# A change to a kernel

A Trainium2 kernel in Tile. Each change is traced through the code before it is run; then its result is given, and at the end why.

## The inputs

From the reference program:

~~~python
D_MODEL = 1024
BATCH = 1
SEQ = 2048
DEPTH = 1
CHUNK = 64
GMLP_BLOCK = 128
SB_QBLOCK = 128
MIX_WIDTH = D_MODEL
WIDTH_A = MIX_WIDTH // 2
WIDTH_B = MIX_WIDTH - WIDTH_A
HEAD_DIM = 64
HEADS_A = WIDTH_A // HEAD_DIM
HEADS_B = WIDTH_B // HEAD_DIM
IN_WIDTH = 3 * WIDTH_A + 4 * WIDTH_B
DEEPNORM_ALPHA = (2 * DEPTH) ** 0.25
DEEPNORM_BETA = (8 * DEPTH) ** -0.25
LN_EPS = 1e-5
kernel_name = "hybrid_gmlp_stickbreaking_deepnorm_adaln"
_first_inputs = setup_inputs
_narrow_inputs = setup_inputs
_drawn_inputs = setup_inputs
def setup_inputs(seed: int = 0) -> dict:
    key = jax.random.key(seed)
    ks = jax.random.split(key, 12)
    f32 = jnp.float32
    x = jax.random.normal(ks[0], (BATCH, SEQ, D_MODEL), f32)
    c = jax.random.normal(ks[1], (BATCH, D_MODEL), f32)
    w_ada = jax.random.normal(ks[2], (DEPTH, D_MODEL, 3 * D_MODEL), f32) * (0.1 * D_MODEL ** -0.5)
    b_ada = jax.random.normal(ks[3], (DEPTH, 3 * D_MODEL), f32) * 0.02
    w_in = jax.random.normal(ks[4], (DEPTH, D_MODEL, IN_WIDTH), f32) * D_MODEL ** -0.5
    ln_v_g = 1.0 + 0.02 * jax.random.normal(ks[5], (DEPTH, WIDTH_A), f32)
    ln_v_b = 0.02 * jax.random.normal(ks[6], (DEPTH, WIDTH_A), f32)
    w_spatial = jax.random.normal(ks[7], (DEPTH, HEADS_A, GMLP_BLOCK, GMLP_BLOCK), f32) * GMLP_BLOCK ** -0.5
    b_spatial = 1.0 + 0.02 * jax.random.normal(ks[8], (DEPTH, HEADS_A, GMLP_BLOCK), f32)
    w_out = jax.random.normal(ks[9], (DEPTH, MIX_WIDTH, D_MODEL), f32) * (MIX_WIDTH ** -0.5 * DEEPNORM_BETA)
    ln_g = 1.0 + 0.02 * jax.random.normal(ks[10], (DEPTH, D_MODEL), f32)
    ln_b = 0.02 * jax.random.normal(ks[11], (DEPTH, D_MODEL), f32)
    return {"x": x, "c": c, "w_ada": w_ada, "b_ada": b_ada, "w_in": w_in,
            "ln_v_g": ln_v_g, "ln_v_b": ln_v_b, "w_spatial": w_spatial, "b_spatial": b_spatial,
            "w_out": w_out, "ln_g": ln_g, "ln_b": ln_b}
def setup_inputs(seed=0):
    import zlib
    import numpy as np
    out = dict(_first_inputs(seed))
    spreads = {}
    factors = {'b_ada': 4.771,
     'ln_v_g': 8.0,
     'ln_v_b': 8.0,
     'b_spatial': 8.0,
     'ln_g': 2.923,
     'ln_b': 2.83}
    for name, (base, spread) in spreads.items():
        noise = np.random.default_rng([zlib.crc32(name.encode()), seed]).standard_normal(out[name].shape)
        drawn = base * np.exp(spread * noise) if base else spread * noise
        out[name] = __import__('jax').numpy.asarray(drawn.astype(out[name].dtype))
    for name, factor in factors.items():
        out[name] = (out[name] * factor).astype(out[name].dtype)
    return out
def setup_inputs(seed=0):
    out = dict(_narrow_inputs(seed))
    wider = {'ln_v_g': 6.09, 'ln_v_b': 5.61, 'b_spatial': 5.46, 'ln_g': 3.28, 'ln_b': 3.29}
    for name, times in wider.items():
        mean = out[name].mean()
        out[name] = (mean + times * (out[name] - mean)).astype(out[name].dtype)
    return out
def setup_inputs(seed=0):
    import zlib
    import numpy as np
    out = dict(_drawn_inputs(seed))
    spreads = {}
    factors = {}
    for name, (base, spread) in spreads.items():
        noise = np.random.default_rng([zlib.crc32(name.encode()), seed]).standard_normal(out[name].shape)
        drawn = base * np.exp(spread * noise) if base else spread * noise
        out[name] = __import__('jax').numpy.asarray(drawn.astype(out[name].dtype))
    for name, factor in factors.items():
        out[name] = (out[name] * factor).astype(out[name].dtype)
    return out
~~~

## The kernel

This version passes the check below.

~~~python
import math
from contextlib import ExitStack
import concourse.bass as bass
import concourse.tile as tile
from concourse import mybir
from concourse.masks import make_identity
from concourse._compat import with_exitstack
F32 = mybir.dt.float32
F32R = mybir.dt.float32r
AF = mybir.ActivationFunctionType
ALU = mybir.AluOpType
PSUM = bass.MemoryType.PSUM
DRAM = bass.MemoryType.DRAM
P = 128
D = 1024
S = 2048
NB = D // P
CH = 512
NC = S // CH
H = 8
HD = 64
WA = 512
EPS = 1e-5
ALPHA = 2.0 ** 0.25
GC2 = 1.0 / 0.044715
GSC = 2.0 * math.sqrt(2.0 / math.pi) * 0.044715
ZSC = 1.0 / math.sqrt(HD)
G_U, G_VA, G_ZA, G_Q, G_K, G_VB, G_ZB = range(7)
@with_exitstack
def layer_kernel(ctx: ExitStack, tc: tile.TileContext, x, c, w_ada, b_ada, w_in, ln_v_g, ln_v_b,
                 w_spatial, b_spatial, w_out, ln_g, ln_b, out):
    nc = tc.nc
    x = x[0]
    c = c[0]
    w_ada = w_ada[0]
    b_ada = b_ada[0]
    w_in = w_in[0]
    w_out = w_out[0]
    out = out[0]
    const = ctx.enter_context(tc.tile_pool(name="const", bufs=1))
    dram = ctx.enter_context(tc.tile_pool(name="dram", bufs=1, space=DRAM))
    k_d = [dram.tile([2, H, HD, CH], F32, name=f"k_d{i}") for i in range(NC)]
    q_d = [dram.tile([2, H, HD, CH], F32, name=f"q_d{i}") for i in range(NC)]
    v_d = [dram.tile([H, 4, P, P], F32, name=f"v_d{i}") for i in range(NC)]
    zb_d = [dram.tile([4, P, CH], F32, name=f"zb_d{i}") for i in range(NC)]
    ht_d = [dram.tile([NB, P, 2, CH], F32, name=f"ht_d{i}") for i in range(NC)]
    gm_d = [dram.tile([P, 4, WA], F32, name=f"gm_d{i}") for i in range(NC)]
    ma_d = [dram.tile([P, 2, 4, CH], F32, name=f"ma_d{i}") for i in range(NC)]
    mb_d = [dram.tile([P, 2, 4, CH], F32, name=f"mb_d{i}") for i in range(NC)]
    wo_d = dram.tile([2, 4, P, 2, 2, 512], F32, name="wo_d")
    gate_d = dram.tile([1, D], F32, name="gate_d")
    store = nc.gpsimd
    def split(hi, lo, src, eng=None, sub=None):
        if eng == "act":
            nc.scalar.copy(hi, src)
        else:
            nc.vector.tensor_copy(hi, src)
        (sub or nc.vector).tensor_tensor(lo, src, hi.bitcast(F32), op=ALU.subtract)
    mhalf = const.tile([P, 1], F32, name="mhalf")
    nc.vector.memset(mhalf, -0.5)
    def rstd(dst, var):
        nc.gpsimd.tensor_scalar(dst, var, EPS, None, op0=ALU.add)
        nc.gpsimd.tensor_tensor(dst, dst, mhalf, op=ALU.pow)
    const.tile([P, 24], F32, name="pad_left")
    ident = const.tile([P, P], F32, name="ident")
    make_identity(nc, ident)
    ones = const.tile([P, P], F32, name="ones")
    nc.vector.memset(ones, 1.0)
    zero = const.tile([P, 1], F32, name="zero")
    nc.vector.memset(zero, 0.0)
    least = const.tile([P, CH], F32, name="least")
    nc.gpsimd.memset(least, 0.0)
    nc.gpsimd.affine_select(least[:, CH - P:CH], least[:, CH - P:CH], pattern=[[-1, P]], compare_op=ALU.is_gt, fill=1.0,
                            base=0, channel_multiplier=1)
    cb = const.tile([3 * NB, P], F32, name="cb")
    nc.scalar.dma_start(cb[0:NB], c.rearrange("(b p) -> b p", p=P))
    nc.scalar.dma_start(cb[NB:3 * NB], b_ada[0:2 * D].rearrange("(b p) -> b p", p=P))
    mod_t = const.tile([P, 2 * NB], F32, name="mod_t")
    vend = const.tile([HD, H, 4 * NC], F32, name="vend")
    warm = const.tile([P, 1], F32, name="warm")
    nc.scalar.activation(warm, zero, AF.Sigmoid)
    right = ctx.enter_context(tc.tile_pool(name="right", bufs=1, side="right"))
    ps = ctx.enter_context(tc.tile_pool(name="ps", bufs=1, space=PSUM))
    def pad_right():
        right.tile([P, 56], F32, tag="pad", bufs=1, name="pad_right")
    def w4(nm, shape=(P, 2, 512), dt=F32R):
        return right.tile(list(shape), dt, tag="w", bufs=16, name=nm)
    def raw4(nm, shape=(P, 2, 512)):
        return right.tile(list(shape), F32, tag="raw", bufs=3, name=nm)
    def ht4(nm, shape=(P, 2, CH), dt=F32R):
        return right.tile(list(shape), dt, tag="ht", bufs=8, name=nm)
    def r2(nm, dt=F32, shape=(P, 512)):
        return right.tile(list(shape), dt, tag="t2", bufs=10, name=nm)
    def pj(nm, shape=(P, 512)):
        return ps.tile(list(shape), F32, tag="pj", bufs=2, name=nm)
    def tr(nm, shape=(P, 512)):
        return ps.tile(list(shape), F32, tag="tr", bufs=3, name=nm)
    def zt(nm):
        return ps.tile([P, 2, CH], F32, tag="z", bufs=1, name=nm)
    def load_w(g, b2, nm):
        raw = raw4(f"raw_{nm}_{b2}")
        nc.sync.dma_start(raw, w_in[b2 * 256:(b2 + 1) * 256, g * 512:(g + 1) * 512]
                          .rearrange("(b p) n -> p b n", p=P))
        return raw
    def room(ws, b2, nm):
        ws.append((w4(f"wh_{nm}_{b2}"), w4(f"wl_{nm}_{b2}")))
        return ws[-1]
    def quarter(ws, g, b2, nm):
        return (load_w(g, b2, nm),) + room(ws, b2, nm)
    def split_steps(ws, g, nm, ahead=1):
        raws = [load_w(g, b2, nm) for b2 in range(ahead)]
        yield
        for b2 in range(4):
            if ahead == 1 and b2 < 3:
                raws.append(load_w(g, b2 + 1, nm))
            split(*room(ws, b2, nm), raws[b2], "act")
            if ahead > 1 and b2 + ahead < 4:
                raws.append(load_w(g, b2 + ahead, nm))
            yield
    def load_ht(ci, nm):
        hts = []
        for b in range(NB):
            ht = ht4(f"ht_{nm}_{ci}_{b}")
            nc.sync.dma_start(ht.bitcast(F32), ht_d[ci][b])
            hts.append(ht)
        return hts
    def mm3(acc, hts, ws, b, m, chan):
        sl = slice(m * P, (m + 1) * P)
        wh, wl = ws[b // 2][0][:, b % 2, :], ws[b // 2][1][:, b % 2, :]
        hh, hl = hts[b][:, 0, :], hts[b][:, 1, :]
        if chan:
            trip = ((wh[:, sl], hh), (wl[:, sl], hh), (wh[:, sl], hl))
        else:
            trip = ((hh[:, sl], wh), (hh[:, sl], wl), (hl[:, sl], wh))
        for i, (l_, r_) in enumerate(trip):
            nc.tensor.matmul(acc, l_, r_, start=(b == 0 and i == 0), stop=(b == NB - 1 and i == 2))
    def project(hts, tiles, nm, first=False, last=False):
        groups = [tiles[0:2]] if first else [[t] for t in tiles[0:2]]
        groups += [[t] for t in tiles[2:-2]]
        groups += [tiles[-2:]] if last else [[t] for t in tiles[-2:]]
        for group in groups:
            accs = [pj(f"{nm}_{t[1]}_{t[2]}_{i}") for i, t in enumerate(group)]
            for b in range(NB + 2 * (len(group) - 1)):
                for i, (acc, (ws, m, chan, put)) in enumerate(zip(accs, group)):
                    if 0 <= b - 2 * i < NB:
                        mm3(acc, hts, ws, b - 2 * i, m, chan)
                        yield 648
                    if b - 2 * i == NB - 1:
                        put(acc)
    def silu(dst, src):
        nc.scalar.activation(dst, src, AF.Sigmoid)
        nc.vector.tensor_tensor(dst, src, dst, op=ALU.mult)
    def gelu(t, dst, src):
        nc.scalar.copy(dst, src)
        nc.scalar.activation(t, dst, AF.Square)
        nc.vector.scalar_tensor_tensor(t, t, GC2, dst, op0=ALU.add, op1=ALU.mult)
        nc.scalar.activation(t, t, AF.Sigmoid, scale=GSC)
        nc.vector.tensor_tensor(dst, dst, t, op=ALU.mult)
    def store_heads(t2, eng, dst, src, nm):
        hi, lo = t2(f"eh_{nm}", F32R), t2(f"el_{nm}", F32R)
        split(hi, lo, src, "act")
        for i, e in enumerate((hi, lo)):
            eng.dma_start(dst[i], e.bitcast(F32))
    def run(gen):
        for _ in gen:
            pass
    def prep_out():
        def load(b):
            raw = raw4(f"woraw_{b}", (P, D))
            nc.sync.dma_start(raw, w_out[b * P:(b + 1) * P, :])
            return raw
        gate = raw4("gate_all", (P, D))
        nc.sync.dma_start(gate, gate_d.broadcast_to([P, D]))
        raws = [load(0), load(1)]
        yield
        for b in range(NB):
            raw = raws[b]
            nc.vector.tensor_tensor(raw, raw, gate, op=ALU.mult)
            for i in range(2):
                cs = slice(i * 512, (i + 1) * 512)
                hi, lo = r2(f"woh_{b}_{i}", F32R), r2(f"wol_{b}_{i}", F32R)
                split(hi, lo, raw[:, cs], "act")
                store.dma_start(wo_d[i, b // 2][:, b % 2, 0, :], hi.bitcast(F32))
                store.dma_start(wo_d[i, b // 2][:, b % 2, 1, :], lo.bitcast(F32))
            if b + 2 < NB:
                raws.append(load(b + 2))
            yield
    kept = [None]
    def qz_chunk(ci, hts, w_q, w_z):
        def put_q(m, acc):
            store_heads(r2, store, q_d[ci].rearrange("two (m h) d s -> two m (h d) s", h=2)[:, m], acc, f"q{ci}_{m}")
        def put_z(m, acc):
            sg = r2(f"sz_{ci}_{m}")
            silu(sg, acc)
            store.dma_start(zb_d[ci][m], sg)
        tiles = [(w_q, m, True, lambda acc, m=m: put_q(m, acc)) for m in range(4)]
        tiles += [(w_z, m, True, lambda acc, m=m: put_z(m, acc)) for m in range(4)]
        yield from project(hts, tiles, f"pqz_{ci}", ci > 0, 0 < ci < NC - 1)
    with ExitStack() as sa:
        pa = sa.enter_context(tc.tile_pool(name="pa", bufs=1))
        def p2(nm, dt=F32):
            return pa.tile([P, CH], dt, tag="t2a", bufs=8, name=nm)
        vrow = pa.tile([4 * NC, 576], F32, name="vrow")
        nc.vector.memset(vrow[:, 512:576], 0.0)
        cb_ps = tr("cb_ps", (P, 3 * NB))
        nc.tensor.transpose(cb_ps, cb, ident[0:3 * NB, 0:3 * NB])
        cb_t = const.tile([P, 3 * NB], F32, name="cb_t")
        nc.vector.tensor_copy(cb_t, cb_ps)
        c_t, bada_t = cb_t[:, 0:NB], cb_t[:, NB:3 * NB]
        def hta(nm, shape=(P, 2, CH), dt=F32R):
            return pa.tile(list(shape), dt, tag="hta", bufs=8, name=nm)
        def load_x(ci, b2):
            xt = pa.tile([P, 4, 256], F32, tag="xt", bufs=4, name=f"xt_{ci}_{b2}")
            nc.sync.dma_start(xt, x[ci * CH:(ci + 1) * CH, b2 * 256:(b2 + 1) * 256]
                              .rearrange("(t p) n -> p t n", p=P))
            return xt
        def turn_x(ci, b, xt):
            tp = tr(f"xT_{ci}_{b}")
            for t in range(4):
                nc.tensor.transpose(tp[:, t * P:(t + 1) * P], xt[:, t, (b % 2) * P:(b % 2 + 1) * P], ident)
            return tp
        def hidden(ci, b, tp):
            hf = p2(f"hf_{ci}_{b}")
            nc.scalar.activation(hf, tp, AF.Identity, bias=mod_t[:, b:b + 1], scale=mod_t[:, NB + b:NB + b + 1])
            return hf, ht4(f"hta_{ci}_{b}") if ci % 2 else hta(f"hta_{ci}_{b}")
        def modulate(ci, b, tp):
            hf, ht = hidden(ci, b, tp)
            split(ht[:, 0, :], ht[:, 1, :], hf)
            if ci < NC - 1:
                nc.gpsimd.dma_start(ht_d[ci][b], ht.bitcast(F32))
            return ht
        def load_ada(b0, nb):
            rows = 4 // nb
            wts = []
            for r in range(NB // rows):
                wt = hta(f"wada_{b0}_{r}", (P, rows, 2, nb * P), F32)
                for i in range(2):
                    nc.sync.dma_start(wt[:, :, i, :], w_ada[r * rows * P:(r + 1) * rows * P,
                                                            i * D + b0 * P:i * D + (b0 + nb) * P]
                                      .rearrange("(b p) n -> p b n", p=P))
                wts += [wt[:, i] for i in range(rows)]
            return wts
        def modulation(b0, nb, wts):
            macc = p2(f"macc_{b0}")[:, 0:2 * nb * P].rearrange("p (two n) -> p two n", two=2)
            yield macc
            for b, wt in enumerate(wts):
                if b == 0:
                    nc.vector.tensor_scalar(macc, wt, c_t[:, b:b + 1], None, op0=ALU.mult)
                else:
                    nc.vector.scalar_tensor_tensor(macc, wt, c_t[:, b:b + 1], macc, op0=ALU.mult, op1=ALU.add)
                yield
        def modulation_sum(b0, nb, macc):
            mod_ps = ps.tile([P, 2 * nb], F32, tag="tr", bufs=3, name=f"mod_ps_{b0}")
            for i in range(2):
                for j in range(nb):
                    nc.tensor.matmul(mod_ps[:, i * nb + j:i * nb + j + 1], macc[:, i, j * P:(j + 1) * P],
                                     ones[:, 0:1], start=True, stop=True)
            return mod_ps
        def modulation_put(b0, nb, mod_ps):
            for i in range(2):
                cs = slice(i * NB + b0, i * NB + b0 + nb)
                nc.vector.scalar_tensor_tensor(mod_t[:, cs], mod_ps[:, i * nb:(i + 1) * nb], float(i), bada_t[:, cs],
                                               op0=ALU.add, op1=ALU.add)
        def make_gate():
            gacc = raw4("gacc", (P, D))
            def load(b):
                wt = raw4(f"wgate_{b}", (P, D))
                nc.sync.dma_start(wt, w_ada[b * P:(b + 1) * P, 2 * D:3 * D])
                return wt
            nxt = load(0)
            yield 0
            for b in range(NB):
                wt, nxt = nxt, load(b + 1) if b < NB - 1 else None
                yield 0
                if b == 0:
                    nc.vector.tensor_scalar(gacc, wt, c_t[:, 0:1], None, op0=ALU.mult)
                else:
                    nc.vector.scalar_tensor_tensor(gacc, wt, c_t[:, b:b + 1], gacc, op0=ALU.mult, op1=ALU.add)
            gate = raw4("gate", (P, D))
            bg = raw4("bgate", (P, D))
            nc.sync.dma_start(bg, b_ada[2 * D:3 * D].unsqueeze(0).broadcast_to([P, D]))
            yield 0
            for i in range(2):
                cs = slice(i * 512, (i + 1) * 512)
                gp = pj(f"gp_{i}")
                nc.tensor.matmul(gp, ones, gacc[:, cs], start=True, stop=True)
                nc.vector.scalar_tensor_tensor(gate[:, cs], gp, 1.0, bg[:, cs], op0=ALU.add, op1=ALU.add)
                yield 0
            nc.gpsimd.dma_start(gate_d, gate[0:1, :])
        def put_k(ci, m, acc):
            store_heads(p2, nc.gpsimd, k_d[ci].rearrange("two (m h) d s -> two m (h d) s", h=2)[:, m], acc, f"k{ci}_{m}")
        vraw, vstep = {}, []
        def put_v(ci, m, acc):
            b = 4 * ci + m
            vraw[b] = r2(f"vr_{b}")
            nc.scalar.copy(vraw[b], acc)
            nc.gpsimd.dma_start(vrow[b:b + 1, 0:512], vraw[b][P - 1:P, :])
            if b < 4 * NC - 1:
                shift_v(b + 1)
            if b == 0:
                shift_v(0)
        def shift_v(b):
            vs = r2(f"vsh_{b}")
            nc.gpsimd.dma_start(vs[1:P, :], vraw[b][0:P - 1, :])
            if b:
                nc.gpsimd.dma_start(vs[0:1, :], vraw[b - 1][P - 1:P, :])
            else:
                nc.gpsimd.memset(vs[0:1, :], 0.0)
            vstep.append((b, vs))
        def step_v(left):
            while len(vstep) > left:
                b, vs = vstep.pop(0)
                vt = pa.tile([P, H, 2, HD], F32R, tag="vt", bufs=2, name=f"vt_{b}")
                nc.vector.tensor_tensor(vs, vs, vraw.pop(b), op=ALU.subtract)
                split(vt[:, :, 0, :], vt[:, :, 1, :], vs.rearrange("p (h d) -> p h d", d=HD), "act")
                nc.gpsimd.dma_start(v_d[b // 4][:, b % 4].rearrange("h p e -> p h e"),
                                    vt.bitcast(F32).rearrange("p h two d -> p h (two d)"))
        def put_vend():
            tp = tr("vendT", (P, H, 4 * NC))
            for h in range(H):
                nc.tensor.transpose(tp[:, h, :], vrow[:, h * HD:h * HD + P], ident[0:4 * NC, 0:4 * NC])
            nc.scalar.copy(vend, tp[0:HD])
        w_k, w_v = [], []
        ET = mybir.EngineType
        with tc.manual_schedule(engines={ET.PE, ET.SP, ET.DVE, ET.Activation}):
            zacc = zt("acc0")
            accs = [(pj("pk_0_0"), w_k, 0, True), (pj("pk_0_1"), w_k, 1, True), (tr("pk_0_2"), w_k, 2, True),
                    (ps.tile([P, 512], F32, tag="pv", bufs=1, name="pk_0_3"), w_k, 3, True),
                    (zacc[:, 0, :], w_v, 3, False), (zacc[:, 1, :], w_v, 2, False)]
            hts = []
            pending = []
            def main(n):
                for b, (acc, ws, m, chan) in pending[0:n]:
                    mm3(acc, hts, ws, b, m, chan)
                del pending[0:n]
            def advance(k=None):
                while k is None or k > 0:
                    if next(msteps, 0) == 0:
                        return
                    k = None if k is None else k - 1
            def high(raw, hi, lo):
                nc.scalar.copy(hi, raw)
            def low(raw, hi, lo, eng):
                eng.tensor_tensor(lo, raw, hi.bitcast(F32), op=ALU.subtract)
            parts = ((0, 1), (1, 1), (2, 2), (4, 2), (6, 2))
            xts = []
            wts = load_ada(*parts[0])
            xts.append(load_x(NC - 1, 0))
            rk = quarter(w_k, G_K, 0, "k")
            rv = None
            msteps = modulation(*parts[0], wts)
            macc = next(msteps)
            advance()
            for n, (b0, nb) in enumerate(parts):
                tps = [turn_x(NC - 1, b0, xts[b0 // 2])]
                mod_ps = modulation_sum(b0, nb, macc)
                main(1)
                fresh = b0 % 2 == 0
                rk0 = rk
                if n < len(parts) - 1:
                    b1, nb1 = parts[n + 1]
                    wts = load_ada(b1, nb1)
                    if n == 0:
                        rv = quarter(w_v, G_VB, 0, "v")
                    msteps = modulation(b1, nb1, wts)
                    macc = next(msteps)
                rv0 = rv
                if fresh:
                    high(*rk0)
                modulation_put(b0, nb, mod_ps)
                if nb == 2:
                    tps.append(turn_x(NC - 1, b0 + 1, xts[b0 // 2]))
                if fresh:
                    low(*rk0, nc.vector)
                hs = []
                for i in range(nb):
                    hs.append(hidden(NC - 1, b0 + i, tps[i]))
                    nc.scalar.copy(hs[i][1][:, 0, :], hs[i][0])
                if fresh:
                    high(*rv0)
                    low(*rv0, nc.gpsimd)
                advance(3)
                for i in range(nb):
                    hf, ht = hs[i]
                    nc.vector.tensor_tensor(ht[:, 1, :], hf, ht[:, 0, :].bitcast(F32), op=ALU.subtract)
                    hts.append(ht)
                    if i < nb - 1:
                        advance(1)
                if n < len(parts) - 1 and b1 % 2 == 0:
                    xts.append(load_x(NC - 1, b1 // 2))
                    rk = quarter(w_k, G_K, b1 // 2, "k")
                    rv = quarter(w_v, G_VB, b1 // 2, "v")
                advance()
                main(len(pending))
                pending += [(b, a) for b in range(b0, b0 + nb) for a in accs]
                main(len(pending) - 6)
            main(len(pending))
        with tc.manual_schedule(engines={ET.PE, ET.SP, ET.DVE, ET.Activation}):
            xnext = [load_x(NC - 2, b2) for b2 in range(NB // 2)]
            for m in range(4):
                put_k(NC - 1, m, accs[m][0])
            for m in range(2):
                put_v(NC - 1, 3 - m, accs[4 + m][0])
            nxt, ht0 = [], hts
            gate_steps = make_gate()
            for ci in range(NC - 1, -1, -1):
                first = ci == NC - 1
                steps = [] if first else [(w_k, m, True) for m in range(4)]
                steps += [(w_v, m, False) for m in range(1 if first else 3, -1, -1)]
                atoms = len(steps) * NB
                due = [atoms - 1 - (NB - 1 - b) * (2 if first else 3) for b in range(NB)]
                xt = xnext if first else [load_x(ci - 1, b2) for b2 in range(NB // 2)] if ci else []
                if ci == NC - 2:
                    for b in range(NB):
                        nc.sync.dma_start(ht_d[NC - 1][b], ht0[b].bitcast(F32))
                for n, (ws, m, tr_) in enumerate(steps):
                    acc = pj(f"pkv_{ci}_{n}")
                    for b in range(NB):
                        mm3(acc, hts, ws, b, m, tr_)
                        while ci and len(nxt) < NB and due[len(nxt)] <= n * NB + b:
                            bb = len(nxt)
                            nxt.append(modulate(ci - 1, bb, turn_x(ci - 1, bb, xt[bb // 2])))
                    (put_k if tr_ else put_v)(ci, m, acc)
                    step_v(3 if not tr_ else 3 - n)
                    if ci < 2:
                        next(gate_steps, None)
                    if ci == 0 and n == 2:
                        w_q = []
                        w_steps = split_steps(w_q, G_Q, "q")
                    if ci == 0 and n >= 2:
                        next(w_steps, None)
                if ci:
                    hts, nxt = nxt, []
            run(gate_steps)
            run(w_steps)
            w_z = []
            w_steps = split_steps(w_z, G_ZB, "z", 2)
            for i, _ in enumerate(qz_chunk(0, hts, w_q, w_z)):
                if i in (3, 9, 17):
                    step_v(2 - (3, 9, 17).index(i))
                if i == 24:
                    put_vend()
                if i in (0, 8, 12, 20, 25):
                    next(w_steps, None)
                if i == 16:
                    hq = load_ht(1, "qz")
    pad_right()
    at = ctx.enter_context(tc.tile_pool(name="at", bufs=1))
    waiting = []
    def later(ns, gen):
        waiting.append([ns, gen])
    def gmlp_v():
        w_va = []
        run(split_steps(w_va, G_VA, "va"))
        ws = [w4(f"ws_{i}", (P, H, P)) for i in range(2)]
        ws_raw = raw4("ws_raw", (P, H, P))
        nc.sync.dma_start(ws_raw, w_spatial[0].rearrange("h i j -> i h j"))
        ws_f = raw4("ws_f", (P, H, P))
        for g in range(2):
            tp = tr(f"wsT_{g}")
            for i in range(4):
                nc.tensor.transpose(tp[:, i * P:(i + 1) * P], ws_raw[:, 4 * g + i, :], ident)
            nc.scalar.copy(ws_f[:, 4 * g:4 * g + 4, :], tp.rearrange("p (a b) -> p a b", b=P))
            yield 900
        nc.vector.memset(ws_f[64:128, :, 0:64], 0.0)
        split(ws[0], ws[1], ws_f)
        bs_t = const.tile([P, H], F32, name="bs_t")
        bs_raw = const.tile([H, P], F32, name="bs_raw")
        nc.sync.dma_start(bs_raw, b_spatial[0])
        tp = tr("bsT", (P, H))
        nc.tensor.transpose(tp, bs_raw, ident[0:H, 0:H])
        nc.vector.tensor_copy(bs_t, tp)
        yield 60
        lvgb = raw4("lvgb", (P, 2, WA))
        nc.sync.dma_start(lvgb[:, 0, :], ln_v_g.broadcast_to([P, WA]))
        nc.sync.dma_start(lvgb[:, 1, :], ln_v_b.broadcast_to([P, WA]))
        for ci in range(NC - 1, -1, -1):
            if ci < NC - 1:
                kept[0] = load_ht(ci, "va")
            hts = kept[0]
            vs = [(w4(f"vh_{ci}_{i}", (P, 4, WA // 2)), w4(f"vl_{ci}_{i}", (P, 4, WA // 2))) for i in range(2)]
            def put_v(t, acc):
                gv = r2(f"gv_{ci}_{t}")
                gelu(r2(f"gt_{ci}_{t}"), gv, acc)
                st = const.tile([P, 6], F32, tag="st6", bufs=2, name=f"st_{ci}_{t}")
                nc.vector.bn_stats(st, gv)
                mv = const.tile([P, 2], F32, tag="mv", bufs=2, name=f"mv_{ci}_{t}")
                nc.vector.bn_aggr(mv, st)
                rs = const.tile([P, 1], F32, tag="rs", bufs=2, name=f"rs_{ci}_{t}")
                rstd(rs, mv[:, 1:2])
                nc.vector.scalar_tensor_tensor(gv, gv, mv[:, 0:1], lvgb[:, 0, :], op0=ALU.subtract, op1=ALU.mult)
                nc.vector.scalar_tensor_tensor(gv, gv, rs, lvgb[:, 1, :], op0=ALU.mult, op1=ALU.add)
                for i, (vh, vl) in enumerate(vs):
                    split(vh[:, t, :], vl[:, t, :], gv[:, i * 256:(i + 1) * 256], "act", nc.gpsimd)
            za_steps = split_steps(w_za, G_ZA, "za")
            for i, ns in enumerate(project(hts, [(w_va, t, False, lambda acc, t=t: put_v(t, acc)) for t in range(4)],
                                           f"pva_{ci}", ci < NC - 1, ci > 0)):
                yield ns
                if ci == 0 and i in (17, 23, 25, 27, 29):
                    next(za_steps)
            for hp in range(H // 2):
                later(8300 + 2000 * hp, mix(ci, hp, vs[hp // 2], ws, bs_t))
    def mix(ci, hp, vs, ws, bs_t):
        mp = tr(f"mp_{ci}_{hp}", (P, 2, 4, HD))
        mx = r2(f"mx_{ci}_{hp}", F32, (P, 4, P))
        for i in range(2):
            h = 2 * hp + i
            cs = slice(h % 4 * HD, (h % 4 + 1) * HD)
            nc.tensor.matmul(mp[:, i], ws[0][:, h, :], vs[0][:, :, cs], start=True, stop=False)
            nc.tensor.matmul(mp[:, i], ws[1][:, h, :], vs[0][:, :, cs], start=False, stop=False)
            nc.tensor.matmul(mp[:, i], ws[0][:, h, :], vs[1][:, :, cs], start=False, stop=True)
        for i in range(2):
            h = 2 * hp + i
            nc.scalar.activation(mx[:, :, i * HD:(i + 1) * HD], mp[:, i], AF.Identity, bias=bs_t[:, h:h + 1])
        store.dma_start(gm_d[ci][:, :, hp * P:(hp + 1) * P], mx)
        yield 660
    def gmlp_uz():
        w_u = []
        u_steps, wo_steps = split_steps(w_u, G_U, "u"), prep_out()
        for ci in range(NC):
            hts = load_ht(ci, "uz") if ci else kept[0]
            mxs, sgs, loaded = {}, {}, {}
            def load_mx(t):
                loaded[t] = r2(f"mxl_{ci}_{t}")
                nc.sync.dma_start(loaded[t], gm_d[ci][:, t, :])
            if ci:
                load_mx(0)
            def put_u(t, acc):
                if t not in loaded:
                    load_mx(t)
                mx = loaded[t]
                if t < 3:
                    load_mx(t + 1)
                gu = r2(f"gu_{ci}_{t}")
                gelu(r2(f"gtu_{ci}_{t}"), gu, acc)
                if t in sgs:
                    nc.vector.tensor_tensor(gu, gu, sgs[t], op=ALU.mult)
                nc.vector.tensor_tensor(mx, mx, gu, op=ALU.mult)
                if t in sgs:
                    later(8000, turn_a(ci, t, mx))
                else:
                    mxs[t] = mx
            def put_za(t, acc):
                sg = r2(f"sga_{ci}_{t}")
                silu(sg, acc)
                if t not in mxs:
                    sgs[t] = sg
                    return
                nc.vector.tensor_tensor(mxs[t], mxs[t], sg, op=ALU.mult)
                later(8000, turn_a(ci, t, mxs[t]))
            u = [(w_u, t, False, lambda acc, t=t: put_u(t, acc)) for t in range(4)]
            za = [(w_za, t, False, lambda acc, t=t: put_za(t, acc)) for t in range(4)]
            tiles = za + u if ci == 0 else u + za if ci == NC - 1 else u[0:2] + za[0:2] + u[2:4] + za[2:4]
            for i, ns in enumerate(project(hts, tiles, f"puz_{ci}", ci > 0, ci < NC - 1)):
                yield ns
                if ci == 0 and i in (6, 8, 18, 25, 28):
                    next(u_steps)
                if ci == 0 and i == 36 or ci and i % 16 == 9:
                    next(wo_steps, None)
    def turn_a(ci, t, mx):
        tp = tr(f"oT_{ci}_{t}", (P, 4, P))
        for m in range(4):
            nc.tensor.transpose(tp[:, m, :], mx[:, m * P:(m + 1) * P], ident)
        oh, ol = r2(f"oh_{ci}_{t}", F32R, (P, 4, P)), r2(f"ol_{ci}_{t}", F32R, (P, 4, P))
        split(oh, ol, tp, "act")
        for i, o_ in enumerate((oh, ol)):
            store.dma_start(ma_d[ci][:, i, :, t * P:(t + 1) * P], o_.bitcast(F32))
        yield 448
    wo, w_za, lgb = [], [], []
    def out_chunk(ci):
        def load_wo(js):
            for j in js:
                w = w4(f"wo_{j}")
                nc.sync.dma_start(w.bitcast(F32), wo_d[j // 8, j % 8 // 2][:, j % 2])
                wo.append(w)
        mts, xrs, sts, early = {}, {}, {}, {}
        def load(t):
            for i in range(2):
                mt = ht4(f"mt_{ci}_{t}_{i}", (P, NB, P))
                nb = 3 if ci == NC - 1 else 4
                for j, src, k in ((0, ma_d, 4), (1, mb_d, nb)):
                    nc.sync.dma_start(mt[:, 4 * j:4 * j + k, :].bitcast(F32), src[ci][:, i, 0:k, t * P:(t + 1) * P])
                mts[t, i] = mt
            xrs[t] = raw4(f"xr_{ci}_{t}", (P, D))
            store.dma_start(xrs[t], x[ci * CH + t * P:ci * CH + (t + 1) * P, :])
            sts[t] = const.tile([P, 2, 6], F32, tag="st12", bufs=4, name=f"ost_{ci}_{t}")
            if not lgb and t == 2:
                for i, v in enumerate((ln_g, ln_b)):
                    w = ht4(f"lgb_{i}", (P, D), F32)
                    nc.sync.dma_start(w, v.broadcast_to([P, D]))
                    lgb.append(w)
        def part(t, c2, acc, blocks):
            for b in blocks:
                w = wo[8 * c2 + b]
                ms = [last[t // 2][i][:, t * P:(t + 1) * P] if ci == NC - 1 and b == NB - 1 else mts[t, i][:, b, :]
                      for i in range(2)]
                for i, (l_, r_) in enumerate(((0, 0), (0, 1), (1, 0))):
                    nc.tensor.matmul(acc, ms[l_], w[:, r_, :], start=(b == 0 and i == 0),
                                     stop=(b == NB - 1 and i == 2))
                yield 648
        def half(t, c2):
            acc, b0 = early.get((ci, t, c2)), NB - 1
            if acc is None:
                acc, b0 = pj(f"po_{ci}_{t}_{c2}"), 0
            cs = slice(c2 * 512, (c2 + 1) * 512)
            yield from part(t, c2, acc, range(b0, NB))
            nc.vector.scalar_tensor_tensor(xrs[t][:, cs], xrs[t][:, cs], ALPHA, acc, op0=ALU.mult, op1=ALU.add)
            nc.vector.bn_stats(sts[t][:, c2, :], xrs[t][:, cs])
        def norm(t):
            xr = xrs[t]
            mv = const.tile([P, 2], F32, tag="mv", bufs=2, name=f"omv_{ci}_{t}")
            nc.vector.bn_aggr(mv, sts[t])
            rs = const.tile([P, 1], F32, tag="rs", bufs=2, name=f"ors_{ci}_{t}")
            rstd(rs, mv[:, 1:2])
            rows = slice(ci * CH + t * P, ci * CH + (t + 1) * P)
            if ci < NC - 1 or t < 2:
                nb = const.tile([P, 1], F32, tag="nb", bufs=2, name=f"onb_{ci}_{t}")
                nc.vector.scalar_tensor_tensor(nb, mv[:, 0:1], -1.0, rs, op0=ALU.mult, op1=ALU.mult)
                nc.scalar.activation(xr, xr, AF.Identity, bias=nb, scale=rs)
                nc.vector.tensor_tensor(xr, xr, lgb[0], op=ALU.mult)
                nc.vector.tensor_tensor(xr, xr, lgb[1], op=ALU.add)
                (nc.sync if ci == NC - 1 else store).dma_start(out[rows, :], xr)
                return
            for cs in (slice(0, 512), slice(512, D)):
                nc.vector.scalar_tensor_tensor(xr[:, cs], xr[:, cs], mv[:, 0:1], lgb[0][:, cs],
                                               op0=ALU.subtract, op1=ALU.mult)
                nc.vector.scalar_tensor_tensor(xr[:, cs], xr[:, cs], rs, lgb[1][:, cs], op0=ALU.mult, op1=ALU.add)
                nc.sync.dma_start(out[rows, cs], xr[:, cs])
        order = [(t, c2) for t in range(4) for c2 in range(2)]
        if ci == 0:
            load_wo(range(NB))
            for t in range(3):
                load(t)
            load_wo(range(NB, 2 * NB))
            order = [(t, c2) for c2 in range(2) for t in range(3)] + order[6:]
        if ci == NC - 1:
            assert len(stored) == 3
        for t, c2 in order:
            if ci == NC - 1 and c2 == 0 and t % 2 == 0:
                assert len(stored) == 3
                load(t)
                for i in range(2):
                    early[ci, t, i] = acc = pj(f"po_{ci}_{t}_{i}")
                    yield from part(t, i, acc, range(NB - 1))
                while len(last) <= t // 2 or slot[0] <= last[t // 2][2]:
                    yield None
            if not c2 and t not in xrs:
                load(t)
            yield from half(t, c2)
            if c2:
                norm(t)
    def a2(nm, dt=F32):
        return at.tile([P, CH], dt, tag="t2", bufs=6, name=nm)
    class Head:
        def __init__(self, ci, h):
            self.k, self.v = {}, {}
            for s_ in range(ci, -1, -1):
                self.k[s_] = at.tile([P, CH], F32R, tag="ks", bufs=6, name=f"ks_{ci}_{h}_{s_}")
                for i in range(2):
                    nc.sync.dma_start(self.k[s_][i * HD:(i + 1) * HD].bitcast(F32), k_d[s_][i, h])
                if s_ == ci:
                    self.q = at.tile([P, 2, CH], F32R, tag="qt", bufs=2, name=f"qt_{ci}_{h}")
                    for i in range(2):
                        nc.sync.dma_start(self.q[i * HD:(i + 1) * HD].bitcast(F32), q_d[ci][:, h].rearrange("two d s -> d two s"))
                self.v[s_] = at.tile([P, 4, P], F32R, tag="vs", bufs=6, name=f"vs_{ci}_{h}_{s_}")
                nc.sync.dma_start(self.v[s_].bitcast(F32), v_d[s_][h].rearrange("b p e -> p b e"))
    heads, outs, zbs, last, stored = {}, {}, {}, [], []
    slot = [0]
    class Unit:
        def __init__(self, ci, h, g, s_, prev):
            self.ci, self.h, self.g, self.s, self.prev = ci, h, g, s_, prev
            self.nm = f"{ci}_{h}_{g}_{s_}"
            self.diag = s_ == ci
            self.wid = [P * (2 * g + 1), P * (2 * g + 2)] if self.diag else [CH, CH]
            self.size = sum(self.wid)
            self.rng = [(slice(j, j + 1), self.wid[j]) for j in range(2)] if self.diag else [(slice(0, 2), CH)]
            self.nkb = self.wid[1] // P
            self.j0 = [0 if (kb + 1) * P <= self.wid[0] else 1 for kb in range(self.nkb)]
        def load(self):
            if self.g == 0 and self.diag:
                heads[self.ci, self.h] = Head(self.ci, self.h)
            if self.g == 1 and self.diag and self.h % 2 == 1:
                m = self.h // 2
                zbs[self.ci, m] = a2(f"zb_{self.ci}_{m}")
                nc.sync.dma_start(zbs[self.ci, m], zb_d[self.ci][m])
        def scores(self):
            hd = heads[self.ci, self.h]
            z = zt(f"z_{self.nm}")
            for j in range(2):
                qs = slice((2 * self.g + j) * P, (2 * self.g + j + 1) * P)
                w_ = self.wid[j]
                nc.tensor.matmul(z[:, j, 0:w_], hd.q[:, 0, qs], hd.k[self.s][:, 0:w_], start=True, stop=False)
                nc.tensor.matmul(z[:, j, 0:w_], hd.q[:, 1, qs], hd.k[self.s][:, 0:w_], start=False, stop=True)
            self.kp = at.tile([P, 2, CH], F32, tag="kp", bufs=3, name=f"kp_{self.nm}")
            for js, w_ in self.rng:
                nc.scalar.activation(self.kp[:, js, 0:w_], z[:, js, 0:w_], AF.Sigmoid, scale=-ZSC)
        def remains(self):
            kp = self.kp
            for j in range(2):
                w_ = self.wid[j]
                keep = kp[:, j, 0:w_][:, ::-1]
                if self.diag:
                    nc.vector.tensor_tensor_scan(keep, keep, least[:, CH - w_:CH][:, ::-1], 1.0, op0=ALU.mult, op1=ALU.max)
                else:
                    nc.vector.tensor_tensor_scan(keep, keep, zero.broadcast_to([P, w_]), self.prev.kp[:, j, 0:1],
                                                 op0=ALU.mult, op1=ALU.add)
        def turn(self, k2):
            if k2 == 0:
                self.wt = [at.tile([P, 4, 256], F32R, tag=tag, bufs=2, name=f"{tag}_{self.nm}") for tag in ("wth", "wtl")]
            if 2 * k2 >= self.nkb:
                return
            tp = tr(f"tr_{self.nm}_{k2}", (P, 2, 256))
            for e in range(2):
                kb = 2 * k2 + e
                for j in range(self.j0[kb], 2):
                    nc.tensor.transpose(tp[:, e, j * P:(j + 1) * P], self.kp[:, j, kb * P:(kb + 1) * P], ident)
            hi, lo = (w[:, 2 * k2:2 * k2 + 2, :] for w in self.wt)
            if self.j0[2 * k2 + 1] == 0:
                split(hi, lo, tp, "act")
            else:
                split(hi[:, 0], lo[:, 0], tp[:, 0], "act")
                split(hi[:, 1, P:256], lo[:, 1, P:256], tp[:, 1, P:256], "act")
        def values(self):
            ci, h, g = self.ci, self.h, self.g
            hd = heads[ci, h]
            if self.diag:
                self.pv = ps.tile([P, 256], F32, tag="pv", bufs=1, name=f"pv_{ci}_{h}_{g}")
            else:
                self.pv = self.prev.pv
            for kb in range(self.nkb):
                cs = slice(self.j0[kb] * P, 256)
                nc.tensor.matmul(self.pv[:, cs], hd.v[self.s][:, kb, :], self.wt[0][:, kb, cs],
                                 start=self.diag and kb == 0, stop=False)
                nc.tensor.matmul(self.pv[:, cs], hd.v[self.s][:, kb, :], self.wt[1][:, kb, cs],
                                 start=False, stop=self.s == 0 and kb == self.nkb - 1)
            if self.s > 0:
                return
            m = h // 2
            if h % 2 == 0 and g == 0:
                outs[ci, m] = a2(f"ot_{ci}_{m}")
            o_t = outs[ci, m]
            hv = at.tile([HD, 256], F32, tag="hv", bufs=2, name=f"hv_{ci}_{h}_{g}")
            r0 = HD * (h % 2)
            with tc.high_priority():
                for j in range(2):
                    b = 4 * ci + 2 * g + j
                    nc.scalar.activation(hv[:, j * P:(j + 1) * P], self.pv[0:HD, j * P:(j + 1) * P], AF.Identity,
                                         bias=vend[:, h, b:b + 1])
                nc.vector.tensor_tensor(o_t[r0:r0 + HD, g * 256:(g + 1) * 256], self.pv[HD:P, :], hv, op=ALU.add)
            final = ci == NC - 1 and m == 3
            if h % 2 == 1 and g == 0 and final:
                outs["hl"] = a2("mh_last", F32R), a2("ml_last", F32R)
            if h % 2 == 1 and final:
                cs = slice(g * 256, (g + 1) * 256)
                nc.vector.tensor_tensor(o_t[:, cs], o_t[:, cs], zbs[ci, m][:, cs], op=ALU.mult)
                split(outs["hl"][0][:, cs], outs["hl"][1][:, cs], o_t[:, cs])
                last.append(outs["hl"] + (slot[0],))
            elif h % 2 == 1 and g == 1:
                nc.vector.tensor_tensor(o_t, o_t, zbs[ci, m], op=ALU.mult)
                hi, lo = a2(f"mh_{ci}_{m}", F32R), a2(f"ml_{ci}_{m}", F32R)
                split(hi, lo, o_t)
                if ci == NC - 1:
                    stored.append(m)
                store.dma_start(mb_d[ci][:, 0, m, :], hi.bitcast(F32))
                store.dma_start(mb_d[ci][:, 1, m, :], lo.bitcast(F32))
    units = []
    for ci in range(NC):
        for h in range(H):
            for g in range(2):
                prev = None
                for s_ in range(ci, -1, -1):
                    prev = Unit(ci, h, g, s_, prev)
                    units.append(prev)
    total = [sum(u.size for u in units if u.ci == ci) for ci in range(NC)]
    done = set()
    phase = ['q1']
    def pieces():
        for ci in range(1, NC):
            phase[0] = f"q{ci}"
            kept[0] = hq if ci == 1 else load_ht(ci, "qz")
            yield from qz_chunk(ci, kept[0], w_q, w_z)
            done.add(ci)
        phase[0] = "va"
        yield from gmlp_v()
        phase[0] = "uz"
        yield from gmlp_uz()
        phase[0] = "out"
        for ci in range(NC):
            yield from out_chunk(ci)
    def with_waiting(gen):
        for ns in gen:
            yield ns
            for w in waiting if ns else ():
                w[0] -= ns
            for w in [w for w in waiting if w[0] <= 0]:
                waiting.remove(w)
                yield from w[1]
    left = dict(q1=64 * 648, q2=64 * 648, q3=64 * 648, va=128 * 648 + 1800 + 16 * 660, uz=256 * 648 + 32 * 224, out=210 * 648)
    rate = dict(q1=4.1, q2=3.2, q3=3.2, va=9.0, uz=4.2, out=4.6)
    stream = with_waiting(pieces())
    debt = [0.0]
    def fill(ns):
        debt[0] += ns
        while debt[0] > 0:
            step = next(stream, None)
            if step is None:
                debt[0] = 0.0
                return
            left[phase[0]] -= step
            debt[0] -= step
    n = len(units)
    load = [0.0] * (n + 3)
    for i, u in enumerate(units):
        for d, part in ((0, 0.25), (1, 0.5), (2, 0.25)):
            load[i + d] += u.size * part if i + d < n + 3 else 0
    with tc.manual_schedule(engines={ET.PE}):
        for i in range(n + 3):
            slot[0] = i
            for u in units[0:2] if i == 0 else units[i + 1:i + 2]:
                while u.ci > 0 and u.ci not in done:
                    fill(648)
                    debt[0] = 0.0
                u.load()
            scale = 1.0 if phase[0][0] == "q" else sum(max(left[p], 0) / rate[p] for p in left) / max(sum(load[i:]), 1)
            f = load[i] * rate[phase[0]] * scale / 3 if i else 6000
            if 2 <= i < n + 2:
                units[i - 2].turn(0)
            fill(f)
            if 1 <= i < n + 1:
                units[i - 1].remains()
            if 2 <= i < n + 2:
                units[i - 2].turn(1)
            fill(f)
            if i < n:
                units[i].scores()
            fill(f)
            if 3 <= i:
                units[i - 3].values()
        slot[0] += 9
        run(stream)
_INS = ['x', 'c', 'w_ada', 'b_ada', 'w_in', 'ln_v_g', 'ln_v_b', 'w_spatial', 'b_spatial', 'w_out', 'ln_g', 'ln_b']
_OUTS = [((1, 2048, 1024), 'float32')]
def kernel(**inputs):
    import numpy as _np
    import concourse.bacc as _bacc
    import concourse.tile as _tile
    from concourse import mybir as _mybir
    from concourse.bass_utils import run_bass_kernel_spmd as _run
    nc = _bacc.Bacc("TRN2", target_bir_lowering=False, num_devices=1)
    arrays, args = {}, []
    for name in _INS:
        a = _np.ascontiguousarray(inputs[name])
        arrays[f"in_{name}_dram"] = a
        args.append(nc.dram_tensor(f"in_{name}_dram", a.shape, _mybir.dt.from_np(a.dtype), kind="ExternalInput").ap())
    for i, (shape, dtype) in enumerate(_OUTS):
        dt = _mybir.dt.from_np(_np.dtype(dtype))
        args.append(nc.dram_tensor(f"out_{i}_dram", shape, dt, kind="ExternalOutput").ap())
    with _tile.TileContext(nc) as tc:
        layer_kernel(tc, *args)
    r = _run(nc, [arrays], core_ids=[0])
    return r.results[0]["out_0_dram"]
~~~

## The check

Each version is built for the chip and then run in the instruction-level simulator with its race detector on. The run must end, and the outputs must be finite and agree with the reference within bounds. A version can fail by a data race, a semaphore race, a deadlock, NaN or inf, wrong values, a read of memory that it has not written, or a refusal by the build. The simulator fills memory that was never written with NaN and refuses most reads of bytes that still belong to an earlier tile. Tile gives a tile its slot at its first write; tiles of one tag take their slots in the order in which the code first writes them, while other ready work may be reordered; a deadlock over slots is found when the kernel is built.

## Change 1, to the kernel above

~~~diff
--- before.py
+++ after.py
@@ -489,9 +489,12 @@
                 rs = const.tile([P, 1], F32, tag="rs", bufs=2, name=f"rs_{ci}_{t}")
                 rstd(rs, mv[:, 1:2])
                 nc.vector.scalar_tensor_tensor(gv, gv, mv[:, 0:1], lvgb[:, 0, :], op0=ALU.subtract, op1=ALU.mult)
-                nc.vector.scalar_tensor_tensor(gv, gv, rs, lvgb[:, 1, :], op0=ALU.mult, op1=ALU.add)
-                for i, (vh, vl) in enumerate(vs):
-                    split(vh[:, t, :], vl[:, t, :], gv[:, i * 256:(i + 1) * 256], "act", nc.gpsimd)
+                def rest(vs=vs):
+                    nc.vector.scalar_tensor_tensor(gv, gv, rs, lvgb[:, 1, :], op0=ALU.mult, op1=ALU.add)
+                    for i, (vh, vl) in enumerate(vs):
+                        split(vh[:, t, :], vl[:, t, :], gv[:, i * 256:(i + 1) * 256], "act", nc.gpsimd)
+                    yield 0
+                later(648, rest())
             za_steps = split_steps(w_za, G_ZA, "za")
             for i, ns in enumerate(project(hts, [(w_va, t, False, lambda acc, t=t: put_v(t, acc)) for t in range(4)],
                                            f"pva_{ci}", ci < NC - 1, ci > 0)):
@@ -615,11 +618,19 @@
             rows = slice(ci * CH + t * P, ci * CH + (t + 1) * P)
             if ci < NC - 1 or t < 2:
                 nb = const.tile([P, 1], F32, tag="nb", bufs=2, name=f"onb_{ci}_{t}")
-                nc.vector.scalar_tensor_tensor(nb, mv[:, 0:1], -1.0, rs, op0=ALU.mult, op1=ALU.mult)
-                nc.scalar.activation(xr, xr, AF.Identity, bias=nb, scale=rs)
-                nc.vector.tensor_tensor(xr, xr, lgb[0], op=ALU.mult)
-                nc.vector.tensor_tensor(xr, xr, lgb[1], op=ALU.add)
-                (nc.sync if ci == NC - 1 else store).dma_start(out[rows, :], xr)
+                def centre():
+                    nc.vector.scalar_tensor_tensor(nb, mv[:, 0:1], -1.0, rs, op0=ALU.mult, op1=ALU.mult)
+                    yield 0
+                def scale():
+                    nc.scalar.activation(xr, xr, AF.Identity, bias=nb, scale=rs)
+                    yield 0
+                def finish():
+                    nc.vector.tensor_tensor(xr, xr, lgb[0], op=ALU.mult)
+                    nc.vector.tensor_tensor(xr, xr, lgb[1], op=ALU.add)
+                    (nc.sync if ci == NC - 1 else store).dma_start(out[rows, :], xr)
+                    yield 0
+                for steps, part_ in ((1, centre()), (2, scale()), (4, finish())):
+                    later(648 * steps, part_)
                 return
             for cs in (slice(0, 512), slice(512, D)):
                 nc.vector.scalar_tensor_tensor(xr[:, cs], xr[:, cs], mv[:, 0:1], lgb[0][:, cs],
@@ -795,6 +806,8 @@
             for w in [w for w in waiting if w[0] <= 0]:
                 waiting.remove(w)
                 yield from w[1]
+        for w in waiting:
+            yield from w[1]
     left = dict(q1=64 * 648, q2=64 * 648, q3=64 * 648, va=128 * 648 + 1800 + 16 * 660, uz=256 * 648 + 32 * 224, out=210 * 648)
     rate = dict(q1=4.1, q2=3.2, q3=3.2, va=9.0, uz=4.2, out=4.6)
     stream = with_waiting(pieces())
~~~

### Trace

1. Hunks in order.
 - `put_v` in `gmlp_v`: the second affine op and the two hi/lo splits into `vh`, `vl` move into a generator `rest`, queued with `later(648, rest())`. Touched: `gv` (tag `t2`, 10 slots), `rs` (2), `lvgb` (tag `raw`, 3), `vh`/`vl` (tag `w`, 16).
 - `norm` in `out_chunk`: its tail becomes `centre`, `scale` and `finish`, queued at 648, 1296 and 2592. Touched: `nb` (2), `mv` (2), `rs` (2), `xr` (tag `raw`, 3), `lgb`, and the store to `out`.
 - `with_waiting`: after the stream ends, whatever is left in `waiting` is run.

2. When does a queued item run? `with_waiting` does `yield ns`, then on resumption `w[0] -= ns`, then runs every item with `w[0] <= 0`. Only afterwards does the inner generator resume. A `put` runs on that inner resumption, so an item queued at 648 sees exactly one further `yield 648`, reaches 0, and runs. The new `yield 0` inside an item goes out through `yield from` and decrements nothing. In `fill` it subtracts 0 from `left` and `debt`, so the amount of work per slot is unchanged, and so is the reading of `slot[0]` and `len(stored)`.

3. Do the closures bind the right things? `gv`, `rs` and `t` are locals of one `put_v` call, so each `rest` has its own. `vs` belongs to the `ci` loop and is rebound there, but `def rest(vs=vs)` freezes it at the call. `lvgb` is assigned once. In `norm`, `xr`, `mv`, `rs`, `nb`, `rows` are per call, `ci` per `out_chunk`. The function named `scale` does not collide with the keyword `scale=rs`. Every name resolves to the intended tile.

4. Is `rest` traced before `mix` reads `vs`? For ci=3, `project(..., first=False, last=True)` ends with the put of t=3 after its last yield. Queue order is then `rest` (648), followed by `mix` at 8300, 10300, 12300, 14300. The next nonzero yield, at the start of ci=2, runs `rest`; `mix(3,0)` needs 13 yields (8424). For ci=0 the next yield is the first of `gmlp_uz`, with the same spacing. `mix` always comes after all four writers, so Tile sees a true read after write.

5. Does the shift change the first-write order of tag `w`? Take ci=2: tiles 0 and 1 are grouped. Yields for b=0,1 are one each, then two per b, so t=0's last is index 12. `mix(3,0)` runs on resumption from 12, then `put_v(0)`, then index 13, then `rest`. Live `w` tiles are 8 of `w_va`, 2 of `ws`, 4 of vs_3, leaving 2 slots; `vh_2_1` and `vl_2_1` need tiles of vs_3 freed, by `mix(3,1)` at index 15 at the earliest. Could that close a cycle? `mix(3,1)` waits on ws, vs_3, a `tr` bank and a `t2` slot for `mx`, none held by the second split of t=0 except `gv_2_0`, one of ten `t2` slots. PE does not wait on these writes before `mix(3,1)`: the `pj` bank of t=0 is released by the first `nc.scalar.copy(dst, src)` in `gelu`. No cycle appears.

6. At ci=0 `next(za_steps)` runs at i = 17, 23, 25, 27, 29. The first `w4` write of `za` is at 23; vs_0 is first written after index 13, so it still comes first. `w_u` is first written later, in `gmlp_uz`. Order in `w` holds.

7. Can `rs` overflow its 2 slots? In a pair, t=0 puts after index 12 and t=1 after index 15, while `rest` of t=0 runs after 13. Single tiles are 8 yields apart. At most one `rs` has an untraced reader when the next is written. `mv` has no reader inside `rest`.

8. `lvgb` now has a reader one yield later. Three `raw` slots: while it is live, the `raw_za` tiles alternate over the other two, each freed by its split. The next new `raw` tile is `raw_u_0` at i=6 of `gmlp_uz`; the final `rest` runs after i=0 there. Its last reader is traced before any tile needs that slot.

9. Now `norm`. For ci=0 the order is (0,0),(1,0),(2,0),(0,1),(1,1),(2,1),(3,0),(3,1), each half 8 yields. `norm(0)` queues; `centre`, `scale`, `finish` run after 1, 2 and 4 yields of (1,1). Then `norm(1)` comes at 8. So `rs`, `mv`, `nb` each have one pending holder against two slots. `nb` gets its first write in `centre`, before the read in `scale`: the delays 1 < 2 < 4 fix that order.

10. `xr` slots: `load(3)` follows `norm(2)` at once, with `xr_0_2` unfinished. Three slots: `xr_0_3` needs that of `xr_0_0`, whose `finish` was traced 12 yields before; `xr_1_0` needs that of `xr_0_1`, likewise finished. A middle trip, ci=1 t=2, takes the slot of `xr_0_3`, whose store was traced during (0,0) of ci=1. In general the reused tile is three back and at most the newest is pending.

11. The last chunk has short halves: are three norms ever pending? t=0 has early banks, so (0,0) and (0,1) take one yield each, then `norm(0)`. t=1 is odd: `early.get` returns None and (1,0) runs 8 yields, enough for all three items. After `norm(1)` comes `load(2)`, whose `raw` slot is that of `xr_2_3`, finished long before; then 14 yields of `part`. `yield None` decrements nothing but comes after those. t=2 and t=3 take the undeferred branch.

12. Are `lgb` tiles written before `finish`? `load(2)` of ci=0 writes them before any half. Is the flush correct? `norm(1)` of ci=3 drains within the 14 yields, so `waiting` is empty at the end and no generator is run twice, since items are removed when run.

13. Operands are unchanged in engine, memory and dtype: `nc.gpsimd` still subtracts SBUF tiles only, and `nb`, `rs` remain [P, 1] SBUF scalars. On one-engine read after write (`nb` after `rs`, `xr` in place) the Trainium skill says the VectorE drain does not make it safe without a wait; Tile supplies those waits from the traced accesses, whose order is kept.

14. Weighing: arithmetic is identical and only trace positions move, by one to four matmul triples. The riskiest new access is the late `rest` write of `vh`/`vl` against `mix`; `later(8300 + 2000 * hp, ...)` against `later(648, rest())` closes it. Next is the two-slot `rs`, closed by the yield spacing counted in steps 7, 9 and 11. The forecast is a pass; the remaining doubt is the builder's scheduling under the moved priorities.

Verdict before the run: it passes the check (chance of passing: 94 in 100).

### Result

The version passed the check. It also gave the right result on a Trainium2 chip.

## Why change 1 passed

A near version read memory that it had not written, or went out of bounds:

~~~text
RuntimeError: Attempt to read data for sbuf tensor vh_3_0_4582 (id: 595) accessed memory that's potentially conflicting with
  - wl_z_1_1877 (line 87, id: 252)
~~~

From that version to this one:

~~~diff
--- before.py
+++ after.py
@@ -490,5 +490,5 @@
                 rstd(rs, mv[:, 1:2])
                 nc.vector.scalar_tensor_tensor(gv, gv, mv[:, 0:1], lvgb[:, 0, :], op0=ALU.subtract, op1=ALU.mult)
-                def rest():
+                def rest(vs=vs):
                     nc.vector.scalar_tensor_tensor(gv, gv, rs, lvgb[:, 1, :], op0=ALU.mult, op1=ALU.add)
                     for i, (vh, vl) in enumerate(vs):
~~~

The weak place is the last row block of each chunk that another follows, ci=3 to ci=1. For ci=3, `put_v` of t=3 runs after the final yield of `project`, and its item needs one more 648. Before that yield arrives, the loop enters ci=2 and executes `vs = [...]` again. `rest` is a generator, so its `for i, (vh, vl) in enumerate(vs)` looks the name up only when it runs. `def rest(vs=vs)` fixes the list at the moment `put_v` is called, so the fourth block goes to `vh_3_*` and `vl_3_*`.

The near version has `def rest():` and is otherwise identical. There t=3 of ci=3 writes into the tiles of ci=2, block 3 of `vh_3_0` is never written, and `mix(3, 0)` reads all four blocks through `vs[0][:, :, cs]`. The message agrees: it names a read of `vh_3_0` over bytes of `wl_z_1`, an earlier tile of tag `w`. The `mix` calls receive `vs[hp // 2]` as an argument, so they kept the right tiles. The deciding rule is Python's late binding of closures, seen in the code; the message confirms it.

The `norm` pieces have no such fault: `xr`, `mv`, `rs`, `nb` and `rows` are locals of one call, and 648, 1296 and 2592 keep them in order.

The trace in hindsight. The forecast was right. Step 3 decided it: "`def rest(vs=vs)` freezes it at the call". Step 4 supplies the timing that makes this matter, since the t=3 item runs only at the first yield of ci=2.

Step 14 is false in "`later(8300 + 2000 * hp, ...)` against `later(648, rest())` closes it": the near version has both lines and still leaves block 3 of `vh_3_0` unwritten, so the closing line is `vs=vs`.

Step 13 is false where it lists "`nb` after `rs`" as a one-engine read after write: `rstd` writes `rs` on `nc.gpsimd` and `centre` reads it on `nc.vector`. The one-engine pairs there are `nb` after `mv` and the two in-place `nc.vector.tensor_tensor` on `xr`. The conclusion stands, since Tile supplies the waits in both cases.

The counts hold on recount: 13 yields (8424) for `mix(3,0)`, index 12 and 15 for the two puts of a first pair, 12 yields from the `finish` of `xr_0_0` to `load(3)`, 14 yields of `part`. The pass settles the doubt about the builder's scheduling.

To carry over. When work inside a loop is moved into a deferred closure or generator, check for each captured name whether the loop rebinds it before the deferred body runs, above all for the last item of a trip, and that the binding is fixed at the call.
